# A change to a kernel

A Trainium2 kernel in Tile. Each change is traced through the code before it is run; then its result is given, and at the end why.

## The inputs

From the reference program:

~~~python
D_MODEL = 1024
BATCH = 1
SEQ = 256
DEPTH = 1
GRID_W = 64
CTX_LEN = 256
EPS = 1e-6
ROPE_THETA = 10000.0
Q_BLOCK = 128
DIFF_HEADS = 4
DIFF_HEAD_DIM = 64
DIFF_V_DIM = 2 * DIFF_HEAD_DIM
DIFF_WIDTH = DIFF_HEADS * DIFF_V_DIM
DIFF_SCALE = DIFF_HEAD_DIM ** -0.5
MLA_HEADS = 4
MLA_NOPE = 128
MLA_ROPE = 64
MLA_V = 128
MLA_Q_RANK = 256
MLA_KV_RANK = 128
MLA_WIDTH = MLA_HEADS * MLA_V
MLA_SCALE = (MLA_NOPE + MLA_ROPE) ** -0.5
MIX_WIDTH = DIFF_WIDTH + MLA_WIDTH
ROPE_PAIRS = DIFF_HEAD_DIM // 4
IN_SPLITS = (DIFF_HEADS * 2 * DIFF_HEAD_DIM,
             DIFF_HEADS * 2 * DIFF_HEAD_DIM,
             DIFF_HEADS * DIFF_V_DIM,
             MLA_Q_RANK,
             MLA_KV_RANK,
             MLA_ROPE)
IN_COLS = sum(IN_SPLITS)
N_EXPERTS = 32
TOP_K = 4
D_FF = 1024
SWIGLU_LIMIT = 7.0
SWIGLU_ALPHA = 1.702
MOE_BLOCK = 128
PLE_DIM = 256
MIX_WIDTH_2 = D_MODEL
POOL_WIDTH = MIX_WIDTH_2 // 2
POOL_WINDOWS = (2, 4, 8, 16)
N_POOL_GROUPS = len(POOL_WINDOWS)
def setup_inputs(seed=0):
    out = dict(first_inputs(seed))
    for name, value in second_inputs(seed + 1).items():
        if name != "x":
            out[name + "_2"] = value
    return out
def setup_inputs(seed=0):
    import zlib
    import numpy as np
    out = dict(_drawn_inputs(seed))
    spreads = {}
    factors = {'attn_norm_w': 3.856,
     'q_norm_w': 8.0,
     'kv_norm_w': 8.0,
     'lambda_q1': 4.064,
     'lambda_q2': 64.0,
     'lambda_k2': 3.886,
     'subln_w': 12.773,
     'router_b': 26.702,
     'b1': 28.535,
     'b2': 35.641,
     'attn_sinks_2': 5.295,
     'ln1_b_2': 2.892,
     'ln2_b_2': 3.158,
     'b_ple_gate_2': 8.0,
     'ffn_norm_w': 4.26}
    for name, (base, spread) in spreads.items():
        noise = np.random.default_rng([zlib.crc32(name.encode()), seed]).standard_normal(out[name].shape)
        drawn = base * np.exp(spread * noise) if base else spread * noise
        out[name] = __import__('jax').numpy.asarray(drawn.astype(out[name].dtype))
    for name, factor in factors.items():
        out[name] = (out[name] * factor).astype(out[name].dtype)
    return out
~~~

## The kernel

This version passes the check below. Parts that the changes do not touch are left out, as marked.

~~~python
import math
from collections import deque
from contextlib import ExitStack
import numpy as np
import concourse.bass as bass
import concourse.tile as tile
from concourse import mybir
F32 = mybir.dt.float32
F32R = mybir.dt.float32r
BF16 = mybir.dt.bfloat16
I32 = mybir.dt.int32
U32 = mybir.dt.uint32
AF = mybir.ActivationFunctionType
OP = mybir.AluOpType
AX = mybir.AxisListType
PSUM = bass.MemoryType.PSUM
D = 1024
KT = 8
NE = 32
SLOTS = 64
EB = 2
WB = 7
TAIL = 5
NL = 5
R1, R2, R3, R4 = 5, 0, 4, 6
EPS = 1e-6
LN_EPS = 1e-5
ALPHA = 2.0 ** 0.25
DIFF_SCALE = 64 ** -0.5
MLA_SCALE = 192 ** -0.5
LAM_INIT = 0.8 - 0.6 * math.exp(-0.0)
SLOPES = [2.0 ** (-(h + 1)) for h in range(8)]
LAST = ("win2", "wout2", "ff1", "ff2", "gate")
WIN = ("cq", "dq0", "dq1", "dk0", "dk1", "dv0", "dv1")
EARLY = ("cq", "kr", "dk0")
PROJ = ("dv0", "u", "dq0", "dk1", "dq1", "dv1")
REST = {"u": 4, "dq0": 4, "dk1": 4, "dq1": 4}
C_ID, C_TRI, C_IOTA, C_COS, C_SIN, C_ALIBI, C_IO32, C_SEL, C_N = 0, 128, 256, 384, 512, 640, 896, 928, 960
def shape_constants():
    kc = np.zeros((128, C_N), np.float32)
    p = np.arange(128)
    kc[:, C_ID:C_ID + 128] = np.eye(128)
    kc[:, C_TRI:C_TRI + 128] = (p[:, None] < p[None, :])
    kc[:, C_IOTA:C_IOTA + 128] = (p % SLOTS)[None, :]
    n = 256
    row = np.repeat(np.arange(n // 64, dtype=np.float32), 64)
    col = np.tile(np.arange(64, dtype=np.float32), n // 64)
    inv = np.float32(10000.0) ** (-np.arange(16, dtype=np.float32) / np.float32(16))
    ang = np.stack([row[:, None] * inv, col[:, None] * inv], axis=1).astype(np.float32)
    cos, sin = np.cos(ang), np.sin(ang)
    c64 = np.stack([cos, cos], axis=2).reshape(n, 64)
    s64 = np.stack([-sin, sin], axis=2).reshape(n, 64)
    for t in range(2):
        kc[:, C_COS + 64 * t:C_COS + 64 * t + 64] = c64[128 * t:128 * t + 128]
        kc[:, C_SIN + 64 * t:C_SIN + 64 * t + 64] = s64[128 * t:128 * t + 128]
    dist = p[:, None] + 128 - np.arange(256)[None, :]
    kc[:, C_ALIBI:C_ALIBI + 256] = np.where((dist >= 0) & (dist < 128), -dist, -1e30)
    kc[:, C_IO32:C_IO32 + 32] = np.arange(32)[None, :]
    kc[:, C_SEL:C_SEL + 32] = (p[:, None] % 32 == np.arange(32)[None, :])
    pool = np.zeros((128, 4, 384), np.float32)
    for g, w in enumerate((2, 4, 8, 16)):
        a = np.zeros((256, 256), np.float64)
        for t in range(256):
            lo = max(t + 1 - w, 0)
            a[t, lo:t + 1] = 1.0 / (t + 1 - lo)
            a[t, t] -= 1.0
        at = a.T
        pool[:, g, :256] = at[:128]
        pool[:, g, 256:] = at[128:, 128:]
    return kc, pool.reshape(128, 1536)
V = {}
_n = 0
for _k, _w in (("c", 8), ("cc", 8), ("bada", 48), ("anw", 8), ("fnw", 8), ("qnw", 2), ("kvw", 1), ("sub", 1),
               ("psc", 4), ("lam", 4), ("rb", 32), ("sink", 8), ("rw", 256)):
    V[_k] = (_n, _n + _w)
    _n += _w
V_N = _n
SHAPES = {
    "x": (256, D), "ctx": (256, D), "colv": (128, V_N), "kc": (128, C_N), "pool": (128, 1536),
    "ada": (D, 6 * D), "win": (7, 128, 2048), "wkr": (128, 1536), "wuq": (128, 1536), "wukv": (128, 1024),
    "wout": (D, D), "w1": (NE, D, 2 * D), "b1": (NE, 2 * D), "w2": (NE, D, D), "b2": (NE, D),
    "rows": (6, D), "win2": (5, 128, 2048), "wpool": (128, 512), "wout2": (D, D), "ff1": (16, 128, 2048),
    "ff2": (4 * D, D), "wple": (256, D), "pT": (128, 512), "wgate": (4, 128, 2048),
}
class Ring:
    def __init__(self, nc, chunks):
        self.nc, self.chunks = nc, chunks
        self.free, self.live = deque(), deque()
        self.nxt = 0
        self.made = 0
        self.short = set()
        self.last = next(i for i, c in enumerate(chunks) if c[0] in LAST) - TAIL
    def add(self, pool, n, short=False):
        if short:
            self.short.add(pool)
        for _ in range(n):
            self.free.append((pool, f"w{self.made}"))
            self.made += 1
        self.pump()
    def pump(self):
        while self.free and self.nxt < len(self.chunks):
            name, src, shape = self.chunks[self.nxt]
            slot = next((s for s in self.free if self.nxt < self.last or s[0] not in self.short), None)
            if slot is None:
                return
            self.free.remove(slot)
            pool, tag = slot
            t = pool.tile([128, 2048], F32, name=tag)
            n = int(np.prod(shape))
            dst = t[:src.shape[0], :n] if len(shape) == 1 else t[:, :n]
            if len(shape) == 2:
                dst = dst.rearrange("p (a b) -> p a b", a=shape[0])
            elif len(shape) == 3:
                dst = dst.rearrange("p (a b c) -> p a b c", a=shape[0], b=shape[1])
            if len(shape) == 3:
                for a in range(shape[0]):
                    self.nc.sync.dma_start(dst[:, a], src[:, a])
            else:
                self.nc.sync.dma_start(dst, src)
            self.live.append((name, dst, (pool, tag)))
            self.nxt += 1
    def has(self, name):
        return any(c[0] == name for c in self.live)
    def take(self, name):
        i = next(i for i, c in enumerate(self.live) if c[0] == name)
        _, t, slot = self.live[i]
        del self.live[i]
        def done():
            self.free.append(slot)
            self.pump()
        return t, done
def w1_view(w, p, c):
    return w[256 * c:256 * c + 256].rearrange("(k p) (g f) -> p k g f", p=128, g=2)[:, :, :, 512 * p:512 * p + 512]
def rows2(w, c):
    return w[256 * c:256 * c + 256].rearrange("(k p) d -> p k d", p=128)
def build(tc, A, out, stop=None):
    nc = tc.nc
    opened = []
    def pool(name, side="left", space=None, bufs=1):
        st = ExitStack()
        kw = dict(name=name, bufs=bufs, reuse_waits="tile")
        if space is not None:
            kw["space"] = space
        else:
            kw["side"] = side
        p = st.enter_context(tc.tile_pool(**kw))
        opened.append(st)
        def close():
            opened.remove(st)
            st.close()
        return p, close
    def finish():
        while opened:
            opened.pop().close()
    pe, act, dve, gps = nc.tensor, nc.scalar, nc.vector, nc.gpsimd
    chunks = []
    def add(name, src, *shape):
        chunks.append((name, src, shape))
    ada = A["ada"]
    later_ada = deque((q, c) for q in (2, 3, 4, 5) for c in range(4))
    for name in EARLY + PROJ:
# ... lines 162 to 164 left out
        elif name == "kr":
            add(name, A["wkr"].rearrange("p (k n) -> p k n", k=KT), KT, 192)
        else:
            add(name, A["win"][WIN.index(name)].rearrange("p (k n) -> p k n", k=KT), KT, 256)
# ... lines 169 to 171 left out
    for c in (2, 3, 0, 1):
        add("wout", rows2(A["wout"], c), 2, D)
# ... lines 174 to 188 left out
    for c in range(5):
        add("win2", A["win2"][c].rearrange("p (k n) -> p k n", k=KT), KT, 256)
    for c in range(4):
        add("wout2", rows2(A["wout2"], c), 2, D)
    for c in range(17):
        if c < 16:
            add("ff1", A["ff1"][c].rearrange("p (k n) -> p k n", k=KT), KT, 256)
        if c:
            add("ff2", rows2(A["ff2"], c - 1), 2, D)
    for c in range(4):
        add("gate", A["wgate"][c].rearrange("p (k n) -> p k n", k=KT), KT, 256)
    ring = Ring(nc, chunks)
# ... lines 201 to 204 left out
    def mm(o, l, r, start=True, stop=True):
        pe.matmul(o, l, r, start=start, stop=stop, skip_group_check=True)
    def parts(hi, lo, src, eng=dve):
        a = act.copy(hi, src)
# ... lines 209 to 211 left out
    kc = cpool.tile([128, C_N], F32, name="kc")
    cv = cpool.tile([128, V_N], F32, name="cv")
    junk = cpool.tile([128, D], BF16, name="junk")
    mod = cpool.tile([128, 4, KT], F32, name="mod")
    mh = cpool.tile([128, 8], F32, name="mh")
    ones = cpool.tile([128, 128], F32, name="ones")
    sel = cpool.tile([128, 32], BF16, name="sel")
    gps.memset(mh, -0.5)
    gps.memset(ones, 1.0)
    warm = cpool.tile([128, 1], F32, name="warm")
    gps.tensor_tensor(warm, ones[:, 0:1], mh[:, 0:1], op=OP.pow)
    def vec(name):
        a, b = V[name]
        return cv[:, a:b]
    ident = kc[:, C_ID:C_ID + 128]
    state = {}
    def rstd_of(pl, ss, n, eps, name):
        w = ss.shape[1]
        v = pl.tile([128, w], F32, name=name + "v", bufs=2)
        dve.tensor_scalar(v, ss, 1.0 / n, eps, op0=OP.mult, op1=OP.add)
        r = pl.tile([128, w], F32, name=name + "r", bufs=2)
        state["pow"] = gps.tensor_tensor(r, v, mh[:, :w], op=OP.pow).ins
        return r
    r1pool, _ = pool("ring1")
    xm, _ = pool("xm")
    hpool, h_close = pool("hT")
    wk, wk_close = pool("work", "right")
    psB, psB_close = pool("psB", space=PSUM)
    psA, psA_close = pool("psA", space=PSUM)
    wl, wl_close = pool("whl")
    xtp, xtp_close = pool("xt", "right")
    xt = {t: xtp.tile([128, D], F32, name="xt", bufs=4) for t in range(4)}
    aw = {}
    def load_ada(j):
        for c in range(2):
            aw[j, c] = xtp.tile([128, 4, 2, 256], F32, name="aw", bufs=4)
            v = ada[512 * c:512 * c + 512, 0:2 * D].rearrange("(k p) (g n) -> p k g n", p=128, g=2)
            for g in range(2):
                nc.sync.dma_start(aw[j, c][:, :, g], v[:, :, g, 256 * j:256 * j + 256])
    nc.sync.dma_start(cv, A["colv"])
    for t in range(2):
        nc.sync.dma_start(xt[2 + t], A["x"][128 * t:128 * t + 128])
    nc.sync.dma_start(kc, A["kc"])
    load_ada(0)
    ring.add(r1pool, 1)
    for t in range(2):
        nc.sync.dma_start(xt[t], A["ctx"][128 * t:128 * t + 128])
    ring.add(r1pool, 1)
    load_ada(1)
    ring.add(r1pool, 1)
    load_ada(2)
    load_ada(3)
    ring.add(r1pool, R1 - 3)
    b1p = cpool.tile([96, 2 * D], BF16, name="b1p")
    def b1_parts():
        w, done = ring.take("b1")
        for h in range(4):
            cols, f = slice(512 * h, 512 * h + 512), w[:, 512 * h:512 * h + 512]
            act.copy(b1p[0:32, cols], f)
            dve.tensor_tensor(f, f, b1p[0:32, cols], op=OP.subtract)
            m = wk.tile([32, 512], BF16, name="b1m")
            act.copy(m, f)
            dve.tensor_tensor(f, f, m, op=OP.subtract)
            act.copy(b1p[32:64, cols], m)
            act.copy(b1p[64:96, cols], f)
        done()
    cs = hpool.tile([128, KT, 32], F32, name="cs")
    gps.memset(cs, 0.0)
    c2 = cv[:, V["c"][0]:V["cc"][1]]
    ce = hpool.tile([128, 16], F32, name="ce")
    act.activation(ce, c2, AF.Exp, scale=-1.0)
    dve.tensor_scalar(ce, ce, 1.0, None, op0=OP.add)
    dve.reciprocal(ce, ce)
    dve.tensor_tensor(cs[:, :, 0:2].rearrange("p k j -> p j k"), ce.rearrange("p (j k) -> p j k", j=2),
                      c2.rearrange("p (j k) -> p j k", j=2), op=OP.mult)
    m0 = hpool.tile([128, 2, KT, 2], F32, name="m0")
    am = hpool.tile([128, KT, 2], F32, name="am")
    def ada_group(j):
        ps = psB.tile([128, 512], F32, name="tp")
        for c in range(2):
            for g in range(4):
                mm(ps[32 * g:32 * g + 32, :], cs[:, 4 * c + g, :], aw[j, c][:, g].rearrange("p a n -> p (a n)"),
                   c == 0, c == 1)
        sb = wk.tile([128, 512], F32, name="pT", bufs=2)
        act.copy(sb, ps)
        o = psA.tile([128, 512], F32, name="tpA")[:, 0:8]
        for b in range(4):
            mm(o[:, 2 * b:2 * b + 2], sb[:, 128 * b:128 * b + 128], kc[:, C_SEL:C_SEL + 2])
        ks = slice(2 * j, 2 * j + 2)
        ba = vec("bada")[:, 0:16].rearrange("p (h k) -> p h k", h=2)[:, :, ks, None].to_broadcast([128, 2, 2, 2])
        dve.tensor_tensor(m0[:, :, ks], o.rearrange("p (h k j) -> p h k j", h=2, k=2), ba, op=OP.add)
        dve.scalar_tensor_tensor(am[:, ks], m0[:, 1, ks], 1.0, vec("anw")[:, ks, None].to_broadcast([128, 2, 2]),
                                 op0=OP.add, op1=OP.mult)
    acc_ada = {}
    later_ada = deque((q, c) for q in (2, 3, 4, 5) for c in range(4))
    def ada_rest():
# ... lines 308 to 329 stand in the diff
        ss = hpool.tile([128, 1], F32, name="ss", bufs=2)
        act.activation(junk, xt[t], AF.Square, accum_out=ss)
        r = rstd_of(hpool, ss, D, EPS, "nx")
        return dve.tensor_scalar(xt[t], xt[t], r, None, op0=OP.mult)
    def tr_x(s):
        norm_x(2 * s)
        last = norm_x(2 * s + 1)
        for k in range(0, KT, 2):
            tp = psB.tile([128, 512], F32, name="sc", bufs=2)
            for j in range(2):
                for t in range(2):
                    tr = pe.transpose(tp[:, 256 * j + 128 * t:256 * j + 128 * t + 128],
                                 xt[2 * s + t][:, 128 * (k + j):128 * (k + j) + 128], ident)
            (act.copy if k % 4 else dve.tensor_copy)(
                xhT[s][:, k:k + 2], tp.rearrange("p (j t) -> p j t", j=2))
        return last.ins, tr.ins
    hTh = hpool.tile([128, KT, 512], F32R, name="hTh")
    hTl = hpool.tile([128, KT, 512], F32R, name="hTl")
    def h_make(s, ks):
        cols = slice(256 * s, 256 * s + 256)
        for k in ks:
            v = xhT[s][:, k]
            dve.tensor_scalar(v, v, am[:, k, 1 - s:2 - s], m0[:, 0, k, 1 - s:2 - s], op0=OP.mult, op1=OP.add)
            act.copy(hTh[:, k, cols], v)
        for k in ks:
            dve.tensor_tensor(hTl[:, k, cols], xhT[s][:, k], hTh[:, k, cols], op=OP.subtract)
    def split_to(pl, src, bufs=3, eng=dve):
        n = src.shape[-1] * (src.shape[1] if len(src.shape) == 3 else 1)
        h = pl.tile([128, 1024], F32R, name="wh", bufs=bufs)[:, :n]
        l = pl.tile([128, 1024], F32R, name="wlo", bufs=bufs)[:, :n]
        if len(src.shape) == 3:
            h = h.rearrange("p (k n) -> p k n", k=src.shape[1])
            l = l.rearrange("p (k n) -> p k n", k=src.shape[1])
        parts(h, l, src, eng)
        return h, l
    def do_rope(dst, src, n):
        tmp = ptp.tile([128, 2, 256], F32, name="rtmp", bufs=1)[:, :, :n]
        def table(c, t):
            return kc[:, c + 64 * t:c + 64 * t + 64][:, None, :].to_broadcast([128, n // 64, 64])
        for t in range(2):
            dve.tensor_tensor(tmp[:, t].rearrange("p (n h k) -> p (n h) k", h=4, k=16).rearrange("p (m h) k -> p m h k", h=2),
                              src[:, t].rearrange("p (m h k) -> p m h k", h=2, k=16)[:, :, ::-1, :],
                              table(C_SIN, t).rearrange("p n (h k) -> p n h k", k=16), op=OP.mult)
            dve.tensor_tensor(dst[:, t].rearrange("p (n k) -> p n k", k=64), src[:, t].rearrange("p (n k) -> p n k", k=64),
                              table(C_COS, t), op=OP.mult)
# ... lines 375 to 378 left out
    def proj(name, banks=None):
# ... lines 380 to 382 left out
        def split(half):
            if half == 0:
                res["w"] = ring.take(name)
# ... lines 386 to 390 left out
        def mms(ks, w):
            if 0 in ks:
                res["o"] = [(banks or (lambda: psA.tile([128, 2, 256], F32, name="pj", bufs=2)))()
                            for _ in range(len(tts) // 2)]
            for b in range(len(tts) // 2):
                for k in ks:
                    for i in range(2):
                        t = tts[2 * b + i]
                        mm3(res["o"][b][:, i, :n], (hTh[:, k, 128 * t:128 * t + 128], hTl[:, k, 128 * t:128 * t + 128]),
                            (w[0][:, k % 4], w[1][:, k % 4]), k == 0 and i == 0, k == KT - 1)
        def post():
            o = res["o"]
            if name == "cq":
# ... lines 404 to 410 left out
                def later():
                    tp = psA.tile([128, 2, 256], F32, name="tpA")
# ... lines 413 to 418 left out
                    h, l = [wk.tile([128, 2, 256], F32R, name=n, bufs=EB) for n in ("e0", "e1")]
                    parts(h, l, f)
                    state["cq"] = h, l
                deferred.append(later)
            elif name == "kr":
# ... lines 424 to 432 left out
                act.copy(kr[:, 0:2, 0], o[0][:, :, 128:192])
                do_rope(kr[:, 2:4, 0], o[1][:, :, 128:192], 64)
                dve.tensor_copy(kr[:, :, 1], kr[:, :, 0])
                def later():
                    tp = psA.tile([128, 512], F32, name="tpA")
# ... lines 438 to 441 left out
                    h, l = [wk.tile([128, 512], F32R, name=n, bufs=EB) for n in ("e0", "e1")]
                    parts(h, l, f)
                    state["ck"] = h, l
                    tp = psB.tile([128, 512], F32, name="tp")
# ... lines 446 to 448 left out
                    act.copy(state["krT"], tp)
                deferred.append(later)
            elif name[:2] == "dq":
# ... lines 452 to 454 left out
                def later():
                    tp = psA.tile([128, 2, 256], F32, name="tpA")
# ... lines 457 to 461 left out
                    for c in range(2):
                        r, o = slice(64 * c, 64 * c + 64), slice(64 - 64 * c, 128 - 64 * c)
                        act.copy(hi[r, :, c], tp[r])
                        dve.tensor_tensor(lo[r], tp[r], hi[r, :, c], op=OP.subtract)
                        act.copy(hi[o, :, c], tp[r])
                    K["q", i] = hi, lo
                    ready.add(name)
                deferred.append(later)
            elif name[:2] == "dk":
                i = int(name[2])
                kb = [ptp.tile([128, 2, 256], F32, name=n, bufs=1) for n in ("pa", "pc")]
                act.copy(kb[0], o[0])
                do_rope(kb[1], o[1], 256)
                def later():
                    K["k", i] = kk = qk.tile([128, 2, 2, 512], F32R, name="K", bufs=2)
                    for h in range(2):
                        tp = psA.tile([128, 512], F32, name="tpA")
# ... lines 479 to 481 left out
                        for c in range(2):
                            r, o = slice(64 * c, 64 * c + 64), slice(64 - 64 * c, 128 - 64 * c)
                            act.copy(kk[r, h, c], tp[r])
                            dve.tensor_tensor(kk[o, h, c], tp[r], kk[r, h, c], op=OP.subtract)
                    ready.add(name)
                deferred.append(later)
            else:
                i = int(name[2])
                for b in range(2):
                    (act.copy if b else dve.tensor_copy)(vD[:, 2 * b:2 * b + 2, 256 * i:256 * i + 256], o[b])
# ... lines 492 to 497 left out
    def unit_uq():
        def mm_nope(w):
            o = [psA.tile([128, 2, 256], F32, name="pj", bufs=2) for _ in range(2)]
# ... lines 501 to 506 left out
        def post_nope():
            for b in range(2):
                (act.copy if b else dve.tensor_copy)(qnT[:, 2 * b:2 * b + 2, :], state["uqo"][b])
        def mm_rope(w):
            o = psB.tile([128, 2, 256], F32, name="sc", bufs=2)
# ... lines 512 to 517 left out
        def post_rope():
            q = ptp.tile([128, 2, 256], F32, name="pd", bufs=1)
            do_rope(q, state["uqr"], 256)
            def later():
                tp = psA.tile([128, 2, 256], F32, name="tpA")
# ... lines 523 to 525 left out
                act.copy(qrT, tp)
            deferred.append(later)
        def split_nope():
            state["uq"] = ring.take("uq")
# ... lines 530 to 535 left out
    def unit_ukv():
        def split():
            w, done = ring.take("ukv")
# ... lines 539 to 541 left out
        def mms(w):
            h, l = state["ck"]
            for i in range(8):
                p = (psA if i % 2 else psB).tile([128, 512], F32, name="pj" if i % 2 else "sc", bufs=2)
# ... lines 546 to 553 left out
                (act.copy if i % 2 else dve.tensor_copy)(dst, p)
            ready.add("ukv")
        return [(split, mms, None)]
    lam = wk.tile([128, 4], F32, name="lam")
    lv = vec("lam")
    dve.tensor_tensor(lam[:, 0:2], lv[:, 0:4:2], lv[:, 1:4:2], op=OP.mult)
    lp = psB.tile([128, 512], F32, name="tp")
    mm(lp[:, 0:2], ones, lam[:, 0:2])
    act.activation(lam[:, 2:4], lp[:, 0:2], AF.Exp)
    nlam = wk.tile([128, 1], F32, name="nlam")
    dve.tensor_tensor(nlam, lam[:, 3:4], lam[:, 2:3], op=OP.subtract)
    dve.tensor_scalar(nlam, nlam, -LAM_INIT, None, op0=OP.add)
    subs = wk.tile([128, 1], F32, name="subs")
# ... lines 567 to 576 left out
    def scores(s):
        kind, i, t = steps[s]
        ts = slice(128 * t, 128 * t + 128)
        b = [psB.tile([128, 512], F32, name="sc", bufs=2) for _ in range(2)]
        for c in range(2):
            if kind == "m":
                mm(b[c], qnT[:, 2 * i + c, ts], knT[:, 2 * i + c, :], True, False)
        for c in range(2):
            half = slice(64 * c, 64 * c + 64)
            if kind == "m":
                mm(b[c], qrT[half, i, ts], krT[half, :], False, True)
            else:
                (qs, ql), ks = K["q", i // 2], K["k", i // 2]
                mm(b[c], qs[:, i % 2, c, ts], ks[:, i % 2, c], True, False)
                mm(b[c], ql[half, i % 2, ts], ks[half, i % 2, c], False, True)
        S[s] = dict(b=b)
    def soft(s):
        kind, i, t = steps[s]
        b = S[s]["b"]
        scale = MLA_SCALE if kind == "m" else DIFF_SCALE
        nb = wk.tile([128, 2], F32, name="nb", bufs=2)
        ss = wk.tile([128, 2], F32, name="ssd", bufs=3)
        es = []
        for c in range(2):
            dve.tensor_reduce(nb[:, c:c + 1], b[c], axis=AX.X, op=OP.max)
            dve.tensor_scalar(nb[:, c:c + 1], nb[:, c:c + 1], -scale, None, op0=OP.mult)
            e = wk.tile([128, 512], F32, name=f"e{c}", bufs=EB)
            act.activation(e, b[c], AF.Exp, bias=nb[:, c:c + 1], scale=scale, accum_out=ss[:, c:c + 1])
            es.append(e)
        dve.reciprocal(ss, ss)
        if kind == "d":
            dve.tensor_tensor(ss[:, 1:2], ss[:, 1:2], nlam, op=OP.mult)
            act.activation(es[1], es[1], AF.Identity, scale=ss[:, 1:2])
# ... lines 610 to 612 left out
    def trans(s):
        S[s]["pT"] = []
        for c, e in enumerate(S[s]["es"]):
            tp = psB.tile([128, 512], F32, name="tp")
            for k in range(4):
                pe.transpose(tp[:, 128 * k:128 * k + 128], e[:, 128 * k:128 * k + 128], ident)
            pT = wk.tile([128, 512], F32, name="pT", bufs=2)
            (dve.tensor_copy if c else act.copy)(pT, tp)
            S[s]["pT"].append(pT)
    def attend(s):
        kind, i, t = steps[s]
        g = (kind, i if kind == "m" else i // 2)
        if g not in groups:
            groups[g] = dict(o=psB.tile([128, 4, 128], F32, name="o"), n=0)
        G = groups[g]
        v = vM if kind == "m" else vD
        for c, pT in enumerate(S[s]["pT"]):
            h = 2 * i + c if kind == "m" else i
            o = G["o"][:, 2 * t + h % 2, :]
            for k in range(4):
                mm(o, pT[:, 128 * k:128 * k + 128], v[:, k, 128 * h:128 * h + 128], k == 0, k == 3)
# ... lines 634 to 639 left out
        G["mix"] = mix = wk.tile([128, 4, 128], F32, name="mix", bufs=2)
# ... lines 641 to 645 left out
        sq = wk.tile([128, 4], F32, name="sqd", bufs=2)
        for i in range(4):
            act.activation(junk[:, :128], o[:, i], AF.Square, accum_out=sq[:, i:i + 1])
        r = rstd_of(wk, sq, 128, EPS, "od")
# ... lines 650 to 652 left out
    def mix_t(g):
        while len(mixT) < 2:
            mixT.append(xm.tile([128, KT, 256], F32R, name="xm", bufs=2))
        tp = psB.tile([128, 512], F32, name="tp")
# ... lines 657 to 659 left out
        if g[0] == "d":
            src = wk.tile([128, 512], F32, name="pT", bufs=2)
# ... lines 662 to 665 left out
    side = dict(next=0)
    def side_steps():
        while side["next"] < len(steps) and step_ready(side["next"]):
            n = side["next"]
# ... lines 670 to 673 left out
            side["next"] += 1
    def run_units(us):
        splits = {0: us[0][0]()}
        for i, (_, m, post) in enumerate(us):
# ... lines 678 to 686 left out
            while i >= 4 and ring.has("ada"):
                ada_rest()
    E = {"cq": proj("cq", lambda: psB.tile([128, 2, 256], F32, name="o")), "kr": proj("kr"),
         "dk0": proj("dk0", lambda: psB.tile([128, 2, 256], F32, name="sc", bufs=2))}
    W = {}
    last = tr_x(1)
    with tc.issue_after(last[0]), tc.issue_after(last[1]):
# ... lines 694 to 724 left out
    dve.tensor_copy(sel, kc[:, C_SEL:C_SEL + 32])
# ... lines 726 to 728 left out
    krT = state["krT"]
    vM = qk.tile([128, 4, 512], F32, name="vM")
    vD = qk.tile([128, 4, 512], F32, name="vD")
    units = []
    for name in PROJ:
        units += unit_uq() + unit_ukv() if name == "u" else unit_proj(name)
    run_units(units)
    ptp_close()
    wl_close()
    h_close()
    psA_close()
    psC, psC_close = pool("psC", space=PSUM)
    r2pool, _ = pool("ring2")
    ring.add(r2pool, R2)
    r3pool, r3_close = pool("ring3")
    ring.add(r3pool, R3, True)
    mxp, mx_close = pool("wout", "right")
    gaB = mxp.tile([128, D], F32, name="gaB")
    seq = [(c, j) for c in (2, 3, 0, 1) for j in range(2)]
    acc = [[psC.tile([128, 512], F32, name="acc", bufs=4) for _ in range(2)] for _ in range(2)]
    def out_units(name, mixT, acc, pl):
        live = {}
        def split(c, j):
            if j == 0:
                live[c] = ring.take(name)
            r = split_to(pl, live[c][0][:, j])
            if j == 1:
                live[c][1]()
            return r
        def mms(i, c, j, w, ts=(0, 1)):
            k = 2 * c + j
            for t in ts:
                for b in range(2):
                    mm3(acc[t][b], [m[:, k, 128 * t:128 * t + 128] for m in mixT],
                        [v[:, 512 * b:512 * b + 512] for v in w], i == 0, i == 7)
        return [(lambda c=c, j=j: split(c, j), lambda w, ts=(0, 1), i=i, c=c, j=j: mms(i, c, j, w, ts))
                for i, (c, j) in enumerate(seq)]
    us = out_units("wout", mixT, acc, mxp)
    ws = {}
    for i, (_, m) in enumerate(us):
        for j in range(i, min(i + 3, len(us))):
            if j not in ws:
                ws[j] = us[j][0]()
        if i < 6:
# ... lines 773 to 780 stand in the diff
            for b in range(2):
                tp = psB.tile([128, 512], F32, name="tp")
                for j in range(4):
                    mm(tp[:, 128 * j:128 * j + 128], mod[:, 0, 4 * b + j:4 * b + j + 1].to_broadcast([128, 128]), ident)
                act.copy(gaB[:, 512 * b:512 * b + 512], tp)
    for t in range(2):
        for i in (6, 7):
            us[i][1](ws[i], (t,))
    for t in range(2):
        for b in range(2):
            cols = slice(512 * b, 512 * b + 512)
            y = wk.tile([128, 512], F32, name=f"e{b}", bufs=EB)
            dve.tensor_tensor(y, acc[t][b], gaB[:, cols], op=OP.mult)
            dve.tensor_tensor(x[:, t, cols], x[:, t, cols], y, op=OP.add)
    mx_close()
    qk_close()
    wk_close()
    psC_close()
    psB_close()
    if stop == "x1":
        for t in range(2):
            nc.sync.dma_start(out[128 * t:128 * t + 128], x[:, t])
        return finish()
    plp, _ = pool("ple", "right")
    ple = plp.tile([128, 2, D], F32, name="ple")
    rowA = plp.tile([128, D], F32, name="rowA")
    nc.scalar.dma_start(rowA, A["rows"][0:1].to_broadcast([128, D]))
    mo, mo_close = pool("moe", "right")
    r4pool, r4_close = pool("ring4")
    ring.add(r4pool, R4, True)
    mw, mw_close = pool("moework", "right")
    rp, rp_close = pool("route", "right")
    psM, psM_close = pool("psM", space=PSUM)
    xh2 = xm.tile([128, 2, D], F32, name="xm", bufs=2)
    a2 = mo.tile([128, KT], F32, name="a2")
    sf = mod[:, 1]
    gf = mod[:, 3]
    dve.scalar_tensor_tensor(a2, mod[:, 2], 1.0, vec("fnw"), op0=OP.add, op1=OP.mult)
    gfB = mo.tile([128, 512], F32, name="gfB")
    gp = psM.tile([128, 512], F32, name="hid", bufs=2)
    for h in range(2):
        for b in range(4):
            mm(gp[64 * h:64 * h + 64, 128 * b:128 * b + 128],
               gf[:, 4 * h + b:4 * h + b + 1].to_broadcast([128, 64]), ident)
    act.copy(gfB, gp)
    trib = rp.tile([128, 128], BF16, name="trib")
    onesb = rp.tile([128, 128], BF16, name="onesb")
    gps.tensor_copy(trib, kc[:, C_TRI:C_TRI + 128])
# ... lines 829 to 834 left out
    def modulated(dst, src, k, eng):
        if eng == 0:
            dve.tensor_scalar(dst, src, a2[:, k:k + 1], sf[:, k:k + 1], op0=OP.mult, op1=OP.add)
        else:
            act.activation(dst, src, AF.Identity, bias=sf[:, k:k + 1], scale=a2[:, k:k + 1])
    hfT = xm.tile([128, KT, 256], F32, name="xm", bufs=2)
    for t in range(2):
        for k4 in range(2):
            tp = psM.tile([128, 4, 128], F32, name="tp", bufs=3)
# ... lines 844 to 849 left out
    rw = vec("rw").rearrange("p (k e) -> p k e", k=KT)
    for t in range(2):
        for k in range(KT):
            mm(lgp[:, t], hfT[:, k, 128 * t:128 * t + 128], rw[:, k], k == 0, k == KT - 1)
# ... lines 854 to 869 left out
    io32 = kc[:, C_IO32:C_IO32 + 32]
# ... lines 871 to 880 left out
    mm(rkp[:, 0], trib, mask[:, 0])
    mm(rkp[:, 1], onesb, mask[:, 0], True, False)
    mm(rkp[:, 1], trib, mask[:, 1], False, True)
# ... lines 884 to 886 left out
    iota2 = kc[:, C_IOTA:C_IOTA + 128].rearrange("p (e s) -> p e s", e=2)
# ... lines 888 to 893 left out
    def gather(oh, xg):
        n = xg.shape[2]
        for k4 in range(2):
            g = psM.tile([128, 4, 128], F32, name="tp", bufs=3)
            for k in range(4):
                for t in range(2):
                    mm(g[:, k, :n], xh2[:, t, 128 * (4 * k4 + k):128 * (4 * k4 + k) + 128], oh[:, t], t == 0, t == 1)
# ... lines 901 to 903 left out
    def gather_pair(q):
        xg[q] = mo.tile([128, KT, 128], F32, name="xg", bufs=2)
# ... lines 906 to 908 left out
    pT = rp.tile([128, 2, 256], F32, name="pT")
    nc.scalar.dma_start(pT, A["pT"].rearrange("p (k t) -> p k t", k=2))
    w, done = ring.take("ple")
    for t in range(2):
        for h in range(2):
            o = psM.tile([128, 512], F32, name="cb", bufs=2)
            for k in range(2):
                mm(o, pT[:, k, 128 * t:128 * t + 128], w[:, k, 512 * h:512 * h + 512], k == 0, k == 1)
            act.copy(ple[:, t, 512 * h:512 * h + 512], o)
# ... lines 918 to 921 left out
    mm(rkp[:, 2], onesb, mask[:, 0], True, False)
    mm(rkp[:, 2], onesb, mask[:, 1], False, True)
# ... lines 924 to 928 left out
    def gemm1(xgs, w, p, selector):
        hid = psM.tile([128, 512], F32, name="hid", bufs=2)
        for k in range(KT):
            wk, done = w(k)
            for h in range(2):
                mm(hid[64 * h:64 * h + 64].rearrange("p (g f) -> p g f", g=2), xgs[:, k, :],
                   wk[:, :, 256 * h:256 * h + 256], k == 0, False)
            done()
        b1v = b1p.rearrange("q (g f) -> q g f", g=2)
        for h in range(2):
            c0 = 512 * p + 256 * h
            mm(hid[64 * h:64 * h + 64].rearrange("p (g f) -> p g f", g=2), selector,
               b1v[:, :, c0:c0 + 256], False, True)
        return hid
    def swiglu(hid):
# ... lines 944 to 947 left out
        act.activation(s, g, AF.Sigmoid, scale=1.702)
# ... lines 949 to 952 left out
    def gemm2(a, w, y, p):
        tp = psM.tile([128, 2, 128], F32, name="tp", bufs=3)
# ... lines 955 to 957 left out
        act.copy(aT, tp)
        for k in range(4):
            wk, done = w(k)
            for d in range(2):
                mm(y[64 * d:64 * d + 64], aT[:, k % 2, 64 * (k // 2):64 * (k // 2) + 64], wk[:, 512 * d:512 * d + 512],
                   p == 0 and k == 0, p == 1 and k == 3)
            done()
    def gated_t(rank, gate, base):
        tp = psM.tile([128, 256], F32, name="tp", bufs=3)
        og = mw.tile([128, 2, 128], F32, name="og", bufs=2)
        for t in range(2):
            src = kc[:, C_IOTA:C_IOTA + 128]
# ... lines 970 to 976 left out
        act.copy(gT, tp)
# ... lines 978 to 982 left out
    def combine2(ys, gT):
        for t in range(2):
            cb = [psM.tile([128, 512], F32, name="cb", bufs=2) for _ in range(2)]
            for d in range(2):
                mm(cb[d], gT[64 * d:64 * d + 64, 128 * t:128 * t + 128], ys[64 * d:64 * d + 64])
            for d in range(2):
                cols = slice(512 * d, 512 * d + 512)
                dve.tensor_tensor(x[:, t, cols], x[:, t, cols], cb[d], op=OP.add)
    def overflow():
        most = nc.values_load(cnt[0:1, 32:33], min_val=0, max_val=256)
        ovw, ovg = [mo.tile([128, KT, 128], F32, name="xg", bufs=2) for _ in range(2)]
        ovw = ovw.rearrange("p k n -> p (k n)")
        with tc.If(most > SLOTS):
            ov, ov_close = pool("over", "right")
            with tc.For_i(0, NE) as e:
# ... lines 998 to 1000 left out
                with tc.If(have > SLOTS):
# ... lines 1002 to 1021 left out
                    for j in range(1, 4):
                        io = ov.tile([128, SLOTS], F32, name="io")
                        dve.tensor_scalar(io, kc[:, C_IOTA:C_IOTA + SLOTS], float(SLOTS * j), None, op0=OP.add)
# ... lines 1025 to 1036 left out
    def b2_term():
# ... lines 1038 to 1048 left out
        act.copy(gdT, gp[:, :256])
        for h in range(2):
            rows = slice(64 * h, 64 * h + 32)
            dve.tensor_tensor(b2x[rows], b2x[rows], gfB[rows], op=OP.mult)
        for t in range(2):
            for h in range(2):
                rows, cols = slice(64 * h, 64 * h + 32), slice(512 * h, 512 * h + 512)
                gp = psM.tile([128, 512], F32, name="cb", bufs=2)
                mm(gp, gdT[rows, 128 * t:128 * t + 128], b2x[rows])
                dve.tensor_tensor(x[:, t, cols], x[:, t, cols], gp, op=OP.add)
    def ring_w(name):
        cur = {}
        def get(k):
            if k % 2 == 0:
                cur["w"] = ring.take(name)
# ... lines 1064 to 1093 left out
    def halves(name):
        live = {}
        def split(half, eng):
            if half == 0:
                live[0] = ring.take(name)
# ... lines 1099 to 1105 left out
    class Stream:
        def __init__(self, splits):
            self.splits, self.out = splits, deque()
        def ahead(self, n=WB, eng=dve):
            while self.splits and len(self.out) < n:
                self.out.append(self.splits.popleft()(eng))
        def next(self, more=True):
            if more:
                self.ahead()
            return self.out.popleft()
# ... lines 1116 to 1120 left out
    for name in order:
        s = halves(name)
        for h in range(2):
            sp.append(lambda eng, s=s, h=h: s(h, eng))
    ws = Stream(sp)
    def first_splits():
        r4_close()
        r3_close()
        w5.append(pool("whl5")[0])
        ws.ahead(2, gps)
        cb = [[psM.tile([128, 512], F32, name=n, bufs=2) for _ in range(2)] for n in ("hid", "cb")]
        for t in range(2):
            for d in range(2):
                mm(cb[t][d], ident, x[:, t, 512 * d:512 * d + 512], True, False)
        return lambda ys, gT: last_combine(cb, ys, gT)
    def to_t(t, bank):
        if not xT:
            xT.extend(xm.tile([128, KT, 256], F32R, name="xm", bufs=2) for _ in range(2))
# ... lines 1139 to 1145 left out
    def last_combine(cb, ys, gT):
        for t in range(2):
            for d in range(2):
                mm(cb[t][d], gT[64 * d:64 * d + 64, 128 * t:128 * t + 128], ys[64 * d:64 * d + 64], False, True)
        for t in range(2):
            for h in range(2):
                cols = slice(512 * h, 512 * h + 512)
                dve.tensor_tensor(x[:, t, cols], cb[t][h], rowA[:, cols], op=OP.mult)
            norm3_end[:] = to_t(t, lambda k: psM.tile([128, 4, 128], F32, name="tp", bufs=3))
        for t in range(2):
            ss = plp.tile([128, 2], F32, name="ss3", bufs=2)
            for h in range(2):
                act.activation(junk[:, :512], cb[t][h], AF.Square, scale=1 / 32, accum_out=ss[:, h:h + 1])
# ... lines 1159 to 1163 left out
            norm3.append((r[:, 1:2], dg))
# ... lines 1165 to 1184 left out
    def weights_still(o):
        for half in range(2):
            w = ws.next()
            for c in range(2):
                for k in range(4):
                    kk = 4 * half + k
                    mm3(o[:, c], (w[0][:, k, 128 * c:128 * c + 128], w[1][:, k, 128 * c:128 * c + 128]),
                        (xT[0][:, kk], xT[1][:, kk]), kk == 0 and c == 0, kk == KT - 1)
        return o
    def tokens_still(o):
        for half in range(2):
            w = ws.next()
            for t in range(2):
                for k in range(4):
                    kk = 4 * half + k
                    mm3(o[:, t], (xT[0][:, kk, 128 * t:128 * t + 128], xT[1][:, kk, 128 * t:128 * t + 128]),
                        (w[0][:, k], w[1][:, k]), kk == 0 and t == 0, kk == KT - 1)
        return o
    def tokens_half(o, ws, t):
        for kk in range(KT):
            w = ws[kk // 4]
            mm3(o[:, t], (xT[0][:, kk, 128 * t:128 * t + 128], xT[1][:, kk, 128 * t:128 * t + 128]),
                (w[0][:, kk % 4], w[1][:, kk % 4]), kk == 0 and t == 0, kk == KT - 1)
    def bank_t(k4):
        return psZ.tile([128, 4, 128], F32, name=("tp", "o")[k4])
    first = bank(), [ws.next(False) for _ in range(2)]
# ... lines 1211 to 1218 left out
    mixT2 = [bt.tile([128, KT, 256], F32R, name=n) for n in ("mix2h", "mix2l")]
# ... lines 1220 to 1222 left out
    for t in range(2):
        act.activation(kS[:, t], kv[:, t, 0:128], AF.Identity, scale=norm3[t][0])
        act.activation(vS[:, t], kv[:, t, 128:256], AF.Identity, scale=norm3[t][0])
    tp = psZ.tile([128, 2, 128], F32, name="tp")
    for t in range(2):
        pe.transpose(tp[:, t], kS[:, t], ident)
    for h in range(2):
        src = tp[64 * h:64 * h + 64].rearrange("p t n -> p (t n)")
        dve.tensor_copy(kT2[0:64, h], src)
        act.copy(kT2[64:128, h], src)
    rB = bt.tile([128, 256], F32, name="rB")
    tp = psZ.tile([128, 256], F32, name="o")
    for t in range(2):
        mm(tp[:, 128 * t:128 * t + 128], ones, norm3[t][1])
    act.activation(rB, tp, AF.Identity, scale=0.125)
# ... lines 1238 to 1240 left out
    alibi = kc[:, C_ALIBI:C_ALIBI + 256]
    sink = vec("sink")
    sk = {}
    def swa_scores(b):
# ... lines 1245 to 1247 left out
        for h in range(8):
            half = slice(64 * (h % 2), 64 * (h % 2) + 64)
            p = psZ.tile([128, 256], F32, name="sc", bufs=2)[:, :n]
            mm(p, q2T[half, h // 2, 128 * b:128 * b + 128], kT2[half, h // 4, 256 - n if b == 1 else 0:n])
# ... lines 1252 to 1265 left out
    def swa_out(b):
# ... lines 1267 to 1269 left out
        for h2 in range(4):
            tp = psZ.tile([128, 2, 2, 128], F32, name="tp")
# ... lines 1272 to 1275 left out
            (act.copy if h2 % 2 else dve.tensor_copy)(eT[:, :, :nt], tp[:, :, :nt])
            for i in range(2):
                h = 2 * h2 + i
                for j in range(nt):
                    kt = j if b else 0
                    mm(o[:, h], eT[:, i, j], vS[:, kt, 64 * (h // 4):64 * (h // 4) + 64], j == 0, j == nt - 1)
# ... lines 1282 to 1284 left out
        tp = psZ.tile([128, 4, 128], F32, name="tp")
# ... lines 1286 to 1288 left out
    def put_mix(src, k0, t0, nt):
        hi = mixT2[0][:, k0:k0 + src.shape[1], t0:t0 + nt]
        act.copy(hi, src)
# ... lines 1292 to 1297 left out
    for i in range(2):
        z = tokens_still(bank())
        for t in range(2):
            act.activation(uS[:, t, 256 * i:256 * i + 256], z[:, t], AF.Identity, scale=norm3[t][0])
    dS = bt.tile([128, 4, 256], F32, name="q2T")
    for i in range(2):
        d = bank()
        for j in range(2):
            g = 2 * i + j
            mm(d[:, j], uS[:, 0, 128 * g:128 * g + 128], poolA[:, g, 0:256], True, False)
            mm(d[:, j, 128:256], uS[:, 1, 128 * g:128 * g + 128], poolA[:, g, 256:384], False, True)
        (act.copy if i else dve.tensor_copy)(dS[:, 2 * i:2 * i + 2], d)
    yp = bt.tile([128, 4, 256], F32, name="uS")
    for i in range(2):
        d = bank()
        for j in range(2):
            g = 2 * i + j
            mm(d[:, j], wpool[:, g], dS[:, g])
# ... lines 1316 to 1322 left out
    def layer_norm(t, acc, g, b):
        st = bk.tile([128, 2, 6], F32, name="st", bufs=2)
        hs = [slice(512 * h, 512 * h + 512) for h in range(2)]
        for h, cols in enumerate(hs):
# ... lines 1327 to 1336 left out
    for k in range(KT - NL):
        w = ws.next()
# ... lines 1339 to 1341 left out
    last = [ws.next(False) for _ in range(NL)]
    ws.ahead(4)
    for t in range(2):
        for b in range(2):
            for i, w in enumerate(last):
                to_acc(acc, mixT2, KT - NL + i, w, t, b, False, i == NL - 1)
# ... lines 1348 to 1357 left out
    def ff1(c):
        o = psZ.tile([128, 2, 256], F32, name="sc", bufs=2)
# ... lines 1360 to 1369 left out
    def ff2(c):
        a = ffT.pop(c)
        for j in range(2):
            w = ws.next()
# ... lines 1374 to 1376 left out
    first = [(psZ.tile([128, 2, 256], F32, name="sc", bufs=2), [ws.next(False), ws.next(False)]) for _ in range(2)]
# ... lines 1378 to 1384 left out
    for c, (o, _) in enumerate(first):
        r = bf.tile([128, 2, 256], F32, name="relu", bufs=2)
        act.activation(r, o, AF.Relu)
        tp = psZ.tile([128, 2, 256], F32, name=("tp", "o")[c])
# ... lines 1389 to 1401 left out
    last = [(ffT[c], j, ws.next(False)) for c in (14, 15) for j in range(2)]
    ws.ahead(4)
    for t in range(2):
        for b in range(2):
            for i, (a, j, w) in enumerate(last):
# ... lines 1407 to 1414 left out
    def gate(o, c, ts):
        cols = slice(256 * c, 256 * c + 256)
# ... lines 1417 to 1424 left out
    for c2 in range(2):
        first = [(bank(), [ws.next(False), ws.next(False)]) for _ in range(2)]
        for t in range(2):
# ... lines 1428 to 1431 left out
            if c2 == 1:
                for c, (o, _) in enumerate(first):
                    gate(o, 2 + c, slice(t, t + 1))
        if c2 == 0:
            with tc.issue_after(end[0]), tc.issue_after(end[1]):
                ws.ahead()
            for c, (o, _) in enumerate(first):
                gate(o, c, slice(0, 2))
    finish()
def lay_out(i):
    def cols(v):
        return np.asarray(v, np.float32).reshape(-1, 128).T
    kc, pool = shape_constants()
    cv = np.zeros((128, V_N), np.float32)
# ... lines 1446 to 1457 left out
    put("lam", np.stack([i[f"lambda_{n}"][0] for n in ("q1", "k1", "q2", "k2")], axis=1))
    put("rb", np.broadcast_to(i["router_b"], (128, 32)))
    put("sink", np.broadcast_to(i["attn_sinks_2"], (128, 8)))
# ... lines 1461 to 1464 left out
    at = {"dq0": 0, "dq1": 256, "dk0": 512, "dk1": 768, "dv0": 1024, "dv1": 1280, "cq": 1536}
    win = np.stack([ktiles(w[:, at[n]:at[n] + 256]) for n in WIN])
    uq = i["w_uq"][0].reshape(256, 4, 192)
    wuq = np.concatenate([ktiles(uq[:, :, :128].reshape(256, 512)), ktiles(uq[:, :, 128:].reshape(256, 256))], axis=1)
    ukv = i["w_ukv"][0].reshape(128, 4, 256)
    wukv = np.concatenate([ukv[:, :, :128].reshape(128, 512), ukv[:, :, 128:].reshape(128, 512)], axis=1)
    w2 = i["w_in_2"][0]
    win2 = np.stack([ktiles(w2[:, c:c + 256]) for c in (1024, 512, 768, 0, 256)])
    return {
        "x": i["x"][0], "ctx": i["ctx"][0], "colv": cv, "kc": kc, "pool": pool, "ada": i["w_ada"][0],
        "win": win, "wkr": ktiles(w[:, 1792:]), "wuq": wuq, "wukv": wukv, "wout": i["w_out"][0],
        "w1": i["w1"][0], "b1": i["b1"][0], "w2": i["w2"][0], "b2": i["b2"][0],
        "rows": np.stack([i["final_norm_w"], i["ln1_g_2"][0], i["ln1_b_2"][0], i["ln2_g_2"][0], i["ln2_b_2"][0],
                          i["b_ple_gate_2"][0]]),
        "win2": win2, "wpool": i["w_pool_2"][0].transpose(1, 0, 2).reshape(128, 512), "wout2": i["w_out_2"][0],
        "ff1": np.stack([ktiles(i["w_ff1_2"][0][:, 256 * c:256 * c + 256]) for c in range(16)]),
        "ff2": i["w_ff2_2"][0], "wple": i["w_ple_2"][0], "pT": ktiles(i["p_2"][0, 0].T),
        "wgate": np.stack([ktiles(i["w_ple_gate_2"][0][:, 256 * c:256 * c + 256]) for c in range(4)]),
    }
def kernel(**inputs):
    import concourse.bacc as bacc
    from concourse.bass_utils import run_bass_kernel_spmd
    laid = lay_out({k: np.asarray(v) for k, v in inputs.items()})
    nc = bacc.Bacc("TRN2", target_bir_lowering=False, num_devices=1)
    arrays, aps = {}, {}
    for name, a in laid.items():
        assert a.shape == SHAPES[name], (name, a.shape)
        arrays[f"in_{name}_dram"] = np.ascontiguousarray(a)
# ... lines 1493 to 1498 left out
~~~

## The check

Each version is built for the chip and then run in the instruction-level simulator with its race detector on. The run must end, and the outputs must be finite and agree with the reference within bounds. A version can fail by a data race, a semaphore race, a deadlock, NaN or inf, wrong values, a read of memory that it has not written, or a refusal by the build. The simulator fills memory that was never written with NaN and refuses most reads of bytes that still belong to an earlier tile. Tile gives a tile its slot at its first write; tiles of one tag take their slots in the order in which the code first writes them, while other ready work may be reordered; a deadlock over slots is found when the kernel is built.

## Change 1, to the kernel above

~~~diff
--- before.py
+++ after.py
@@ -308,22 +308,21 @@
         w, done = ring.take("ada")
         q, c = later_ada.popleft()
         if c == 0:
-            if q >= 4:
-                ada_sum(q - 2)
-            acc_ada[q] = x[:, q % 2]
-        a = acc_ada[q]
+            acc_ada[q] = psA.tile([128, 512], F32, name="ad")
         for j in range(2):
-            sc = cs[:, 2 * c + j, 0:1]
-            if c == 0 and j == 0:
-                act.activation(a, w[:, j], AF.Identity, scale=sc)
-            else:
-                dve.scalar_tensor_tensor(a, w[:, j], sc, a, op0=OP.mult, op1=OP.add)
+            for h in range(2):
+                g = 2 * h + j
+                mm(acc_ada[q][32 * g:32 * g + 32, :], cs[:, 2 * c + j, :], w[:, j, 512 * h:512 * h + 512], c == 0, c == 3)
         done()
+        if c == 3:
+            ada_sum(q)
     def ada_sum(q):
-        a = acc_ada.pop(q)
-        o = psB.tile([128, 512], F32, name="tp")[:, 0:KT]
+        sb = wk.tile([128, 512], F32, name="pT", bufs=2)
+        act.copy(sb, acc_ada.pop(q))
+        o = psA.tile([128, 512], F32, name="tpA")[:, 0:KT]
         for b in range(KT):
-            mm(o[:, b:b + 1], a[:, 128 * b:128 * b + 128], ones[:, 0:1])
+            r = slice(64 * (b // 4), 64 * (b // 4) + 64)
+            mm(o[:, b:b + 1], sb[r, 128 * (b % 4):128 * (b % 4) + 128], kc[r, C_SEL:C_SEL + 1])
         dve.tensor_tensor(mod[:, q - 2], o, vec("bada")[:, KT * q:KT * q + KT], op=OP.add)
     xhT = [xm.tile([128, KT, 256], F32, name="xm", bufs=2) for _ in range(2)]
     def norm_x(t):
@@ -773,8 +772,6 @@
             m(ws[i])
         if i == 5:
             b1_parts()
-            for q in (4, 5):
-                ada_sum(q)
             for t in range(2):
                 nc.sync.dma_start(x[:, t], A["x"][128 * t:128 * t + 128])
         if i == 0:
~~~

### Trace

1. The hunks, in order.
- Hunk 1a, `ada_rest`: the accumulator moves from `x[:, q % 2]` in SBUF to a new PSUM tile in `psA`, tag "ad", [128, 512] fp32. The ScalarE and VectorE chain becomes four matmuls per chunk. `ada_sum(q)` is called at `c == 3` for every q.
- Hunk 1b, `ada_sum`: adds `sb` (tag "pT" in `wk`, bufs=2) and a ScalarE copy out of "ad". `o` moves from `psB` "tp" to `psA` "tpA". The eight matmuls read `sb[r, ...]` and `kc[r, C_SEL:C_SEL + 1]` with `r` = 0:64 or 64:128.
- Hunk 2: removes `ada_sum(4)` and `ada_sum(5)` from the `wout` loop at `i == 5`.

2. Is there PSUM room for "ad"? Each tag is padded to a bank. While `psA` is open, the printed tags are:
- `psB`: "tp" 1, "sc" 2, "o" 1, which makes 4 banks.
- `psA`: "tpA" 1, "pj" 2, which makes 3 banks, and "ad" brings it to 4.

The total is 8 of 8. A cross-check: after `psA_close()`, `psC` takes "acc" with bufs=4 beside the 4 banks of `psB`, also 8, so `psB` holds no more than 4. Tags in omitted lines of `psA` are not shown. On the printed lines it fits exactly.

3. The accumulation by hand. A chunk `w` is indexed `w[:, j]` and was added onto a 1024-wide row of `x`, so it is [128, 2, 1024], and `cs[:, 2 * c + j]` pairs with k-tile 2c+j.
- c=0, j=0, h=0: g=0, partitions 0:32, k=0, columns 0:512, start.
- c=0, j=0, h=1: g=2, partitions 64:96, k=0, columns 512:1024, start.
- c=0, j=1: g=1 (32:64) and g=3 (96:128), k=1, start.
- c=2: the same four quadrants, k=4 and 5, accumulating.
- c=3: k=6 and 7, stop.

Does a start clear a neighbour's bits? The Trainium skill, page "PSUM — Partial Sum Buffer", states that `first_mm` clears the bank only over the quadrants the matmul writes, and that groups in different quadrants of one bank are independent. Each g owns one quadrant with M=32. No other tile shares the bank, since "ad" is its own tag. All four use rows 0:128 as contraction and differ in column tile only, which may share a bank.

4. What `sb` holds. `gps.memset(cs, 0.0)` zeroes all 32 columns, and columns 0:2 get silu of c and cc. So partition 32g holds the c product, 32g+1 the cc product, and the other 30 hold zeros. All 128 × 512 elements of "ad" are written at c=0, so `act.copy(sb, acc_ada.pop(q))` reads only written bytes.

5. The selector arithmetic. `kc[p, C_SEL]` is 1 where p % 32 == 0.
- b=0: r=0:64, `sb` columns 0:128; picks partitions 0 and 32, that is g=0 and g=1, h=0, even and odd k. Features 0:128.
- b=3: columns 384:512, features 384:512.
- b=4: r=64:128, columns 0:128; picks 64 and 96, g=2 and 3, h=1, features 512:640.
- b=7: features 896:1024.

Column b is feature block b, matching the old `a[:, 128 * b:128 * b + 128]` against `ones`. The sum over eight k-tiles is complete and uses column 0 of `cs` as before. Both operands start at the same partition, 0 or 64, so the operands are legal. The values are right if the accesses are ordered.

6. The writes into `o`. `o` is `psA.tile([128, 512], F32, name="tpA")[:, 0:KT]`: one tile, one bank. Every matmul has M=128, so it writes all four quadrants. Matmuls b=0..3 have K=64 with operands at partition 0; b=4..7 have K=64 at partition 64. The Trainium skill, page "TensorE: Matmul & The Clock Gate", states that the row of the tile position follows the start partition of `lhsT` and `rhs`, and that matmuls in distinct row groups run concurrently. So b=3 is in row tile 0, b=4 in row tile 64, and they are neighbours on TensorE.

7. What orders b=3 and b=4? They read disjoint parts of `sb` and write columns 3 and 4 of `o`, so no data dependency joins them. Tile gives two TensorE instructions queue order only, and that order does not suffice across row tiles of one tiling mode writing one bank × quadrant. The Trainium skill, page "PSUM — Partial Sum Buffer", states that different row tiles cannot access one bank at once and software must synchronise them; measured, such writes to one bank × quadrant raise the collision error, or give silently wrong sums at 1–2 columns. These matmuls have one column. All eight depend on the same `act.copy` and the same "tpA" slot, so all become ready together and issue back to back. No printed line puts a wait between them. The old code used K=128 for all eight, a single row tile. Elsewhere the kernel keeps row tiles apart: `combine2` gives each `d` its own `cb[d]`, and `scores` gives each `half` its own `b[c]`. This is a PSUM bank conflict, first met in `ada_sum(2)` and again for q=3, 4, 5.

8. Slots. "ad" has one slot: the tile for q=3 is first written after `act.copy` of q=2, which is issued at c=3 of q=2, so it is released in time. The "tpA" and "pT" tiles of `ada_sum` are written and read within the call. `ada_rest` runs from the loop in `run_units`, and `side_steps` lines 670 to 673 are left out, so whether a "pT" tile is held across the call is not shown. The printed `later()` bodies open and consume their "tpA" tiles inside. No cycle follows from the printed lines.

9. Pool lifetimes and hunk 2. `ada_rest` runs from the loop in `run_units`, as before the change, so all sixteen calls already came before `h_close()`, and `psA_close()` follows it directly. `ada_sum(4)` and `ada_sum(5)` now run at their own c=3, so `mod[:, 2]` and `mod[:, 3]` are written before `a2` and `gf` read them. `mod[:, 0]` is written earlier than before, ahead of `gaB`. The removed block carried reads of `x`, on which the DMA into `x[:, t]` waited. Nothing writes or reads `x` in `ada_rest` now, so that wait is no longer needed.

10. The weighing. Space fits at exactly 8 banks, the flags and indices are right, and every new read has a writer. The one fault is that of steps 6 and 7: matmuls from row tiles 0 and 64 write the single "tpA" bank with only queue order between them. It holds on every schedule, while an unseen ninth bank or a slot cycle is only possible. The forecast is a data race, a PSUM bank conflict in `ada_sum`.

Verdict before the run: it fails with a data race (chance of passing: 12 in 100).

### Result

The version failed with a data race.

~~~text
PsumBankConflict: PSUM bank conflict (core 0): PE WRITE(tpA_1174) and the earlier PE WRITE(tpA_1174) both use PSUM bank 4, partitions 0-31, and nothing orders them: the earlier instruction is PE instruction #637 and engine PE is only synchronized with PE instructions through #629. PSUM collision: two Tensor Engine matmuls from different row tiles (stationary operands at SBUF partitions 0 and 64, tiling mode 64x128) write the same PSUM bank quadrant (partitions 0-127 and 0-127) without ordering. The PE array runs different row tiles of one tiling mode concurrently; on trn2 this is NRT error 1004 (PSUM_COLLISION) at 4 or more fp32 columns per matmul and silently wrong sums at 1-2 columns.
Prior Instruction I-1178 :  PE Matmult out=[dt.float32@tpA_1174_set+3:[[512, 128], [1, 1]]] in=[dt.float32@kc_59_set+928:[[960, 64], [1, 1]], dt.float32@pT_1172_set+384:[[512, 64], [1, 128]]] start_tensor_calc=True stop_tensor_calc=True tile_size=(64, 128) tile_position=(0, 0) 
Current Instruction I-1179 :  PE Matmult out=[dt.float32@tpA_1174_set+4:[[512, 128], [1, 1]]] in=[dt.float32@kc_59_set+62368:[[960, 64], [1, 1]], dt.float32@pT_1172_set+32768:[[512, 64], [1, 128]]] start_tensor_calc=True stop_tensor_calc=True tile_size=(64, 128) tile_position=(64, 0) 
~~~

## Trying a fix

Steps 6 and 7 found this. I-1178 (b=3, `tpA_1174_set+3`, position (0, 0)) and I-1179 (b=4, `tpA_1174_set+4`, position (64, 0)) write bank 4 unordered, through the added `r` slices. The sum needs full-height operands: `ident` columns 0, 32, 64 and 96 can select the halves instead.

~~~diff
--- before.py
+++ after.py
@@ -321,7 +321,7 @@
         act.copy(sb, acc_ada.pop(q))
         o = psA.tile([128, 512], F32, name="tpA")[:, 0:KT]
-        for b in range(KT):
-            r = slice(64 * (b // 4), 64 * (b // 4) + 64)
-            mm(o[:, b:b + 1], sb[r, 128 * (b % 4):128 * (b % 4) + 128], kc[r, C_SEL:C_SEL + 1])
+        for b in range(4):
+            for j in range(2):
+                mm(o[:, b:KT:4], sb[:, 128 * b:128 * b + 128], ident[:, 32 * j:128:64], j == 0, j == 1)
         dve.tensor_tensor(mod[:, q - 2], o, vec("bada")[:, KT * q:KT * q + KT], op=OP.add)
     xhT = [xm.tile([128, KT, 256], F32, name="xm", bufs=2) for _ in range(2)]
~~~

All eight matmuls now contract 128 partitions in one row tile, so queue order suffices. For each b, rows 0 and 32 sum into column b, rows 64 and 96 into b + 4. The next b's start clears bits, not finished data. No tile or bank is added. The new risks are the strided two-column output and a slot or ordering fault behind the old stop; the build already accepted the allocation, so a pass is likely. Chance of passing: 86 in 100.

The patched version passed the check.

The run confirms that the full-height `ident` selection ends the conflict and gives values within bounds; the patched version was not run on a chip. The patch cures the fault: all eight matmuls of `ada_sum` share one row tile, so no wait is added. It keeps the whole change and gives up only the `r` half slices. The try's sentence that the sum needs full-height operands is too strong: separate PSUM tiles for the two halves, or a wait between the row tiles, would also keep their writes apart. Neither was run.

## Why change 1 failed

The rule that decides is the one in the message and in the PSUM page cited in step 7: different row tiles of one tiling mode may not write one bank × quadrant at once, and software must order them. By the message a chip is harmed too: one-column matmuls like these give silently wrong sums (not run on a chip). Before the change `a[:, 128 * b:128 * b + 128]` against `ones[:, 0:1]` kept every matmul in one row tile, where queue order is enough.

The trace in hindsight. Steps 6 and 7 decided it, and they hold.

Step 2 rested on unseen tags of `psA`; the build succeeded, so "ad" fit. Step 8 rested on the omitted `side_steps` lines; no slot deadlock was found at build, and the patched version ran to its end. Step 3 inferred the chunk shape [128, 2, 1024] from use; the chunk lines are omitted, but the patched version's outputs agree with the reference. Step 9's claim that all sixteen `ada_rest` calls precede `h_close()` rests on omitted lines; the pass agrees with it without showing the order. The message does not name q, so "first met in `ada_sum(2)`" is likely, not confirmed.

To carry over. When a change slices matmul operands to start at different SBUF partitions, list the PSUM bank and quadrants each matmul writes; two row tiles of one tiling mode into one bank × quadrant need separate PSUM tiles, a wait or an explicit drain, or to become one row tile, as with a full 128-row contraction and a masked selector.
